# A change to a kernel

A Trainium2 kernel in Tile for eight cores. Each change is traced through the code before it is run; then its result is given, and at the end why.

## The inputs

From the reference program:

~~~python
D_MODEL = 1024
BATCH = 1
SEQ = 256
DEPTH = 2
N_EVEN = (DEPTH + 1) // 2
N_ODD = DEPTH // 2
A_QK_DIM = 64
A_V_DIM = 2 * A_QK_DIM
A_WIDTH = D_MODEL // 2
A_HEADS = A_WIDTH // A_V_DIM
ROPE_DIM = A_QK_DIM // 4
ROPE_THETA = 500000.0
Q_BLOCK = 128
B_WIDTH = D_MODEL // 2
B_HEADS = 8
B_HEAD_DIM = B_WIDTH // B_HEADS
CONV_WIDTH = 4
LRU_C = 8.0
IN_WIDTH = 3 * A_WIDTH + 2 * B_WIDTH
POOL_WINDOWS = (2, 4, 8, 16)
POOL_GROUPS = len(POOL_WINDOWS)
POOL_GROUP_DIM = D_MODEL // POOL_GROUPS
FFN_DIM = 2816
N_EXPERTS = 8
TOP_K = 2
EXPERT_DIM = 3584
NORM_EPS = 1e-6
SUBLN_EPS = 1e-5
kernel_name = "hybrid_diffattn_rglru_pool_moe"
~~~

The reference program's inputs, by name, type and shape, before any split over the cores:

~~~text
x: bfloat16 [1, 256, 1024]
ln_mix_even: bfloat16 [1, 1024]
w_in_even: bfloat16 [1, 1024, 2560]
lam_q1: bfloat16 [1, 64]
lam_k1: bfloat16 [1, 64]
lam_q2: bfloat16 [1, 64]
lam_k2: bfloat16 [1, 64]
subln_g: bfloat16 [1, 128]
conv_w: bfloat16 [1, 4, 512]
conv_b: bfloat16 [1, 512]
rg_wa: bfloat16 [1, 8, 64, 64]
rg_ba: bfloat16 [1, 8, 64]
rg_wx: bfloat16 [1, 8, 64, 64]
rg_bx: bfloat16 [1, 8, 64]
rg_lam: bfloat16 [1, 512]
w_out_even: bfloat16 [1, 1024, 1024]
ln_ffn_even: bfloat16 [1, 1024]
ffn_wg: bfloat16 [1, 1024, 2816]
ffn_wu: bfloat16 [1, 1024, 2816]
ffn_wd: bfloat16 [1, 2816, 1024]
ln_mix_odd: bfloat16 [1, 1024]
pool_w: bfloat16 [1, 4, 256, 256]
pool_scale: bfloat16 [1, 1024]
ln_ffn_odd: bfloat16 [1, 1024]
router_w: bfloat16 [1, 1024, 8]
moe_wg: bfloat16 [1, 8, 1024, 3584]
moe_wu: bfloat16 [1, 8, 1024, 3584]
moe_wd: bfloat16 [1, 8, 3584, 1024]
final_g: bfloat16 [1024]
~~~

## The kernel

This version passes the check below. Parts that the changes do not touch are left out, as marked.

~~~python
import ml_dtypes
import numpy as np
from concourse import bass, mybir
BF = mybir.dt.bfloat16
F16 = mybir.dt.float16
F32 = mybir.dt.float32
U32 = mybir.dt.uint32
ACTF = mybir.ActivationFunctionType
ALU = mybir.AluOpType
AXX = mybir.AxisListType.X
GROUPS = [list(range(8))]
ALLAX = ("core_a", "core_b", "hbm")
EPS = 1e-6
NS = 80
NO = 256 - NS
HO = NO // 2
DEPTH = 4
def input_shard_spec():
    return {
        "conv_w": (None, None, ALLAX),
        "conv_b": (None, ALLAX),
        "rg_wa": (None, ALLAX, None, None),
# ... lines 23 to 33 left out
    }
def _tables():
    bf = lambda a: a.astype(ml_dtypes.bfloat16)
    h16 = lambda a: a.astype(np.float16).view(ml_dtypes.bfloat16)
# ... lines 38 to 58 left out
def kernel(tc, ins, outs):
    nc = tc.nc
    out = outs[0]
    pid = nc.partition_id()
# ... lines 63 to 69 left out
    SYNC = mybir.DependencyInfo(mybir.DependencyClass.Sync, mybir.DependencyReason.DATA)
    NOSYNC = mybir.DependencyInfo(mybir.DependencyClass.NoSync, mybir.DependencyReason.DATA)
    bulk = []
    def bulk_dma(o, i):
        d = nc.sync.dma_start(out=o, in_=i)
        if len(bulk) >= DEPTH:
            tc.add_manual_dep(d.ins, bulk[-DEPTH].ins.name, SYNC, reason="bulk depth")
        bulk.append(d)
        return d
# ... lines 79 to 81 left out
    with const as cp, moe as mp, ps as pp:
        def bank(shape, dt=F32, name="b"):
            return pp.tile(shape, dt, name=name, tag="ps")
        def warm(src, n):
            w = bank([128] + list(src.shape[1:]), F32, "warm")
            for _ in range(n):
                nc.tensor.matmul(w[:], onesm[:], src, start=True, stop=True)
        ta = cp.tile([128, 384], BF, name="ta")
        ident = ta[:, 0:128]
        ident16 = ta[:, 128:256].bitcast(F16)
        upper = ta[:, 256:384]
        iota = cp.tile([128, 256], BF, name="iota")
        vb = cp.tile([128, 32], F32, name="vb")
        onesm = cp.tile([128, 128], BF, name="onesm")
        ones1 = cp.tile([128, 128], BF, name="ones1")
        pw = cp.tile([128, 4, 2, 256], BF, name="pw")
        pw16 = pw[:].bitcast(F16)
        rwf = cp.tile([128, 8, 8], F32, name="rwf")
        cf = cp.tile([128, 4, 32], F16, name="cf")
        h3T = cp.tile([128, 8, 32], F32, name="h3T")
        gateh = cp.tile([32, 8, 1], F32, name="gateh")
        wcol = cp.tile([128, 2, 1], F32, name="wcol")
        hA = cp.tile([128, 2, 1024], F16, name="hA")
        wc = mp.tile([128, 7, 2, 8, 512], BF, name="mw")
        epst = cp.tile([128, 2], F32, name="epst")
        nc.vector.memset(epst[:, 0:1], EPS)
        nc.vector.memset(epst[:, 1:2], 1e-5)
        lnt = cp.tile([128, 8], F32, name="lnt")
        nc.scalar.preload_act_table_set("natural_log_exp_and_others")
        def rsqrt(o, i, tmp, e=0):
            n = i.shape[0]
            nc.scalar.activation(tmp, i, ACTF.Ln, bias=epst[0:n, e : e + 1])
            nc.scalar.activation(o, tmp, ACTF.Exp, scale=-0.5)
        G_LFE, G_LMO, G_LFO, G_FIN = 0, 8, 16, 24
        early = tc.sbuf_pool(name="early", bufs=1)
        with early as ep:
            x = ep.tile([128, 2, 1024], BF, name="x", tag="S4b")
            xv = ins["x"][0].rearrange("(a p) d -> p a d", p=128)
            rows0 = ep.tile([8, 128], BF, name="rows0")
            rowsA = ep.tile([7, 128], BF, name="rowsA")
            rowsC = ep.tile([3, 128], BF, name="rowsC")
            rowsB = ep.tile([32, 128], BF, name="rowsB")
            prow = ep.tile([1, 1024], BF, name="prow", tag="S5")
            nc.vector.memset(onesm[:], 1.0 / 1024.0)
            ji = ep.tile([128, 384], mybir.dt.int32, name="ji", tag="S4")
            nc.gpsimd.iota(ji[:], [[1, 384]], base=-128, channel_multiplier=-1)
            jm = ep.tile([128, 384], BF, name="jm")
# ... lines 129 to 132 left out
            kcs = ep.tile([128, 2, 256], F16, name="kcs", tag="U1")
            qcs = ep.tile([128, 2, 128], F16, name="qcs")
# ... lines 135 to 139 left out
            win = ep.tile([128, 4, 8, 128], BF, name="win", tag="S8")
# ... lines 141 to 147 left out
            wax = ep.tile([64, 128], BF, name="wax")
# ... lines 149 to 152 left out
            rot16 = ep.tile([128, 128], F16, name="rot16")
# ... lines 154 to 158 left out
            mk = ep.tile([128, 256], BF, name="mk")
            nc.vector.tensor_scalar(mk[:], jm[:, bass.ds(128 - b128, 256)], 0.0, -1e30, ALU.is_gt, ALU.mult)
            nc.vector.tensor_scalar(upper, jm[:, 128:256], 0.0, None, ALU.is_gt)
            jr = ep.tile([128, 256], mybir.dt.int32, name="jr", tag="R1")
# ... lines 163 to 177 left out
            rwr = ep.tile([8, 1024], BF, name="rwr")
            nc.gpsimd.dma_start(out=rwr[:], in_=ins["router_w"][0].rearrange("(k p) e -> k (p e)", p=128))
            cfr = ep.tile([1, 128], F16, name="cfr")
# ... lines 181 to 183 left out
            woa = ep.tile([128, 4, 128], BF, name="woa")
            wor = ep.tile([128, 4, 128], BF, name="wor", tag="t1", bufs=2)
            nc.sync.dma_start(out=woa[:], in_=ins["w_out_even"][0, 0:512, :].rearrange("(h p) f -> p h f", p=128))
            nc.sync.dma_start(out=wor[:], in_=ins["w_out_even"][0, 512:1024, :].rearrange("(p j) f -> p j f", j=4))
            wgu = ep.tile([128, 8, 704], BF, name="wgu", tag="S11")
# ... lines 189 to 194 left out
            wdn = ep.tile([128, 3, 1024], BF, name="wdn")
# ... lines 196 to 204 left out
            ssq = ep.tile([128, 2], F32, name="ssq")
            rcol = ep.tile([128, 2], F32, name="rcol")
            junk = ep.tile([128, 2, 1024], BF, name="junk", tag="S4")
# ... lines 208 to 213 left out
            v0 = ep.tile([128, 8], F32, name="v0")
            nc.vector.tensor_copy(v0[:], pv0[:])
            rd = ep.tile([128, 2, 128], F16, name="rd")
            for a in range(2):
                nc.vector.tensor_scalar(rd[:, a, :], ident16, rcol[:, a : a + 1], None, ALU.mult)
            xT = ep.tile([128, 8, 256], F16, name="xT", tag="xT")
# ... lines 220 to 227 left out
            PE_ = {mybir.EngineType.PE}
            xb = ep.tile([64, 259], F16, name="xb")
            nc.gpsimd.memset(xb[:, 0:3], 0.0)
            gbs = ep.tile([128, 256], F32, name="gbs")
            gb = gbs[64:128, :]
            wj = ep.tile([64, 4, 128], F16, name="wj")
            cb16 = ep.tile([64, 1], F16, name="cb16")
            hb = ep.tile([128, 1], F32, name="hb")
            va = ep.tile([128, 7], F32, name="va")
            vc = ep.tile([128, 3], F32, name="vc")
            C_CB, C_LAM, C_BG = 4, 5, 6
            qs = ep.tile([128, 384], F16, name="qs", tag="U3")
            qc = ep.tile([128, 384], F16, name="qc", tag="U4")
            qkr = ep.tile([128, 384], F16, name="qkr")
            v = ep.tile([128, 2, 128], F16, name="v")
            lpr = ep.tile([128, 2], F32, name="lpr")
            onesf = ep.tile([128, 128], F32, name="onesf")
            nc.gpsimd.memset(lpr[:], 0.0)
            nc.gpsimd.memset(onesf[:], 1.0)
            lam4 = ep.tile([128, 4], F32, name="lam4")
            sg8 = ep.tile([128, 1], F32, name="sg8")
            mx = ep.tile([128, 12], F32, name="mx")
            pr = ep.tile([128, 2, 256], F16, name="pr")
            wt = ep.tile([128, 256], F16, name="wt")
            wT = ep.tile([128, 2, 128], F16, name="wT")
            on = ep.tile([128, 4], F32, name="on")
            oj = ep.tile([128, 128], F32, name="oj", tag="wTj")
            onb = ep.tile([128, 128], F16, name="onb")
            oT = ep.tile([128, 128], F16, name="oT")
            with tc.manual_schedule(engines=PE_):
# ... lines 258 to 306 left out
                plam = bank([128, 2], F32, "plam")
                nc.tensor.matmul(plam[:], onesf[:], lpr[:], start=True, stop=True)
                nc.scalar.activation(lam4[:, 0:2], plam[:], ACTF.Exp)
                nc.vector.tensor_tensor(lam4[:, 2:3], lam4[:, 1:2], lam4[:, 0:1], ALU.subtract)
                nc.vector.tensor_scalar(lam4[:, 3:4], lam4[:, 2:3], -0.2, None, ALU.add)
                nc.vector.reciprocal(mx[:, 6:8], mx[:, 4:6])
                nc.vector.scalar_tensor_tensor(mx[:, 8:9], mx[:, 4:5], mx[:, 7:8], lam4[:, 3:4], ALU.mult, ALU.mult)
                nc.vector.scalar_tensor_tensor(wt[:], pr[:, 1, :], mx[:, 8:9], pr[:, 0, :], ALU.mult, ALU.add)
                nc.gpsimd.tensor_scalar(mx[:, 9:10], mx[:, 6:7], float(1.0 / np.sqrt(128.0)), None, ALU.mult)
                pwt = bank([128, 2, 128], F16, "pwt")
# ... lines 317 to 320 left out
                for a in range(2):
                    nc.tensor.matmul(po[:], wT[:, a, :], v[:, a, :], start=a == 0, stop=a == 1)
                nc.scalar.activation(oj[:], po[:], ACTF.Square, scale=mx[:, 9:10], accum_out=on[:, 0:1])
                rsqrt(on[:, 1:2], on[:, 0:1], lnt[:, 2:3], 1)
                nc.vector.tensor_scalar(onb[:], po[:], on[:, 1:2], mx[:, 6:7], ALU.mult, ALU.mult)
                pot = bank([128, 128], F16, "pot")
                nc.tensor.transpose(pot[:], onb[:], ident16)
                oTi = nc.vector.tensor_scalar(oT[:], pot[:], sg8[:], None, ALU.mult)
            sp = ep.tile([64, 8], F32, name="sp")
            lamp = va[0:64, C_LAM : C_LAM + 1]
            nc.gpsimd.tensor_scalar(sp[:, 3:4], lamp, -1.0, None, ALU.mult)
            nc.vector.tensor_tensor(sp[:, 0:1], sp[:, 3:4], lamp, ALU.max)
            nc.scalar.activation(sp[:, 1:2], sp[:, 0:1], ACTF.Exp, scale=-1.0)
            nc.scalar.activation(sp[:, 2:3], sp[:, 1:2], ACTF.Ln, bias=1.0)
            nc.vector.tensor_scalar(sp[:, 4:5], sp[:, 3:4], 0.0, None, ALU.max)
            nc.gpsimd.tensor_tensor(sp[:, 4:5], sp[:, 4:5], sp[:, 2:3], ALU.add)
            nc.gpsimd.tensor_scalar(sp[:, 5:6], sp[:, 4:5], -8.0, None, ALU.mult)
            nc.gpsimd.tensor_scalar(sp[:, 6:7], sp[:, 4:5], -16.0, None, ALU.mult)
            eg = ep.tile([128, 256], F32, name="eg", tag="U2")
            nc.scalar.activation(eg[:], pg[:, 0:256], ACTF.Exp, scale=-1.0, bias=hb[:])
            nc.scalar.activation(eg[:], eg[:], ACTF.Ln, bias=1.0)
            tr = ep.tile([64, 256], F32, name="tr", tag="U5")
            nc.scalar.activation(tr[:], eg[0:64, :], ACTF.Exp, scale=-1.0)
            a2 = ep.tile([64, 256], F32, name="a2", tag="U6")
            nc.scalar.activation(a2[:], tr[:], ACTF.Exp, scale=sp[:, 6:7])
            ti = ep.tile([64, 256], F32, name="ti", tag="U7")
            nc.scalar.activation(ti[:], eg[64:128, :], ACTF.Exp, scale=-1.0)
            nc.scalar.activation(a2[:], a2[:], ACTF.Ln, bias=1.0, scale=-(1.0 - 2.0**-24))
            nc.scalar.activation(a2[:], a2[:], ACTF.Exp, scale=0.5)
            av = ep.tile([64, 256], F32, name="av", tag="U8")
            nc.scalar.activation(av[:], tr[:], ACTF.Exp, scale=sp[:, 5:6])
            xc = ep.tile([64, 256], F32, name="xc")
            nc.vector.tensor_scalar(xc[:], xb[:, 3:259], va[0:64, 3:4], va[0:64, C_CB : C_CB + 1], ALU.mult, ALU.add)
            for j in (2, 1, 0):
                nc.vector.scalar_tensor_tensor(xc[:], xb[:, j : j + 256], va[0:64, j : j + 1], xc[:], ALU.mult, ALU.add)
            nc.vector.tensor_tensor(ti[:], ti[:], xc[:], ALU.mult)
            nc.vector.tensor_tensor(ti[:], ti[:], a2[:], ALU.mult)
            hs = ep.tile([64, 256], F32, name="hs", tag="U9")
            nc.vector.tensor_tensor_scan(hs[:], av[:], ti[:], 0.0, ALU.mult, ALU.add)
            g2 = ep.tile([128, 256], F32, name="g2", tag="U10")
            gu_ = g2[64:128, :]
            nc.gpsimd.tensor_tensor(gu_, gb, gb, ALU.mult)
            nc.gpsimd.tensor_scalar(gu_, gu_, 0.044715, 1.0, ALU.mult, ALU.add)
            nc.gpsimd.tensor_tensor(gu_, gu_, gb, ALU.mult)
            nc.scalar.activation(gu_, gu_, ACTF.Exp, scale=-1.5957691216057308)
            nc.scalar.activation(gu_, gu_, ACTF.Ln, bias=1.0)
            nc.scalar.activation(gu_, gu_, ACTF.Exp, scale=-1.0)
            gg = ep.tile([64, 256], F32, name="gg", tag="R1")
            nc.vector.tensor_tensor(gg[:], gu_, gb, ALU.mult)
            rec = ep.tile([64, 256], BF, name="rec")
            nc.vector.tensor_tensor(rec[:], hs[:], gg[:], ALU.mult)
            recA = ep.tile([128, 4, 256], BF, name="recA")
            oA = ep.tile([128, 8, 128], F16, name="oA")
            with tc.collective(replica_groups=GROUPS, shared_outs=[recA[:], oA[:]], sems=2) as cc:
                i1 = cc.remote_dma_broadcast_einops(recA[:], rec[:], remote_sem=cc.sems[0], repeat="R (q j) f -> S (R q) j f", sizes={"j": 4})
                i2 = cc.remote_dma_broadcast_einops(oA[:], oT[:], remote_sem=cc.sems[1], repeat="R p f -> S p R f")
                cc.wait_inc(cc.sems[0], i1, acquire=[recA[:]])
                cc.wait_inc(cc.sems[1], i2, acquire=[oA[:]])
            pvb = bank([128, 32], BF, "pvb")
            nc.tensor.transpose(pvb[:], rowsB[:], ident[0:32, 0:32])
            vbi = nc.vector.tensor_copy(vb[:], pvb[:])
            tc.add_manual_dep(vbi.ins, oTi.ins.name, NOSYNC, reason="after attention")
            for k in range(8):
                if k % 2 == 0:
                    nc.vector.tensor_scalar(wgu16[:, k, :], wgu[:, k, :], vb[:, G_LFE + k : G_LFE + k + 1], None, ALU.mult)
                else:
                    nc.scalar.activation(wgu16[:, k, :], wgu[:, k, :], ACTF.Copy, scale=vb[:, G_LFE + k : G_LFE + k + 1])
            ppw = bank([128, 512], F32, "ppw0"), bank([128, 512], F32, "ppw1")
            for j in range(2):
                nc.tensor.matmul(ppw[j][:], ones1[0:1, :], prow[0:1, j * 512 : (j + 1) * 512], start=True, stop=True)
            pm = bank([128, 256], F32, "pm")
            with tc.manual_schedule(engines=PE_):
                for a in range(2):
                    nc.tensor.matmul(pm[:, a * 128 : (a + 1) * 128], x[:, a, bass.ds(pid * 128, 128)], ident, start=a == 0, stop=False)
                for j in range(4):
                    nc.tensor.matmul(pm[:], wor[:, j, :], recA[:, j, :], start=False, stop=False)
                for h in range(4):
                    nc.tensor.matmul(pm[:], woa[:, h, :], oA[:, 2 * h : 2 * h + 2, :], start=False, stop=h == 3)
            h1o = ep.tile([128, 256], BF, name="h1o")
            nc.vector.tensor_copy(h1o[:], pm[:])
            sqo = ep.tile([128, 256], BF, name="sqo", tag="R9")
            nc.scalar.activation(sqo[:], pm[:], ACTF.Square)
            psq = bank([1, 256], F32, "psq")
            nc.tensor.matmul(psq[:], onesm[:, 0:1], sqo[:], start=True, stop=True)
            sso = ep.tile([1, 256], F32, name="sso")
            ssi = nc.vector.tensor_copy(sso[:], psq[:])
            h1A = ep.tile([128, 8, 272], BF, name="h1A")
            ssA = ep.tile([8, 256], F32, name="ssA")
            nc.gpsimd.memset(h1A[:, :, 0:16], 0.0)
            h1v = h1A[:, :, 16:272]
            with tc.collective(replica_groups=GROUPS, shared_outs=[h1v, ssA[:]], sems=2) as cc:
                i1 = cc.remote_dma_broadcast_einops(h1v, h1o[:], remote_sem=cc.sems[0], repeat="R p f -> S p R f")
                i2 = cc.remote_dma_broadcast_einops(ssA[:], sso[:], remote_sem=cc.sems[1], repeat="R p f -> S (R p) f")
                warm(h1o[:], 18)
                cc.wait_inc(cc.sems[0], i1, acquire=[h1v])
                cc.wait_inc(cc.sems[1], i2, acquire=[ssA[:]])
            for g in range(4):
                for i in range(2):
                    pwi = nc.vector.scalar_tensor_tensor(pw16[:, g, i, :], pw[:, g, i, :], vb[:, G_LMO + 2 * g + i : G_LMO + 2 * g + i + 1],
                                                   ppw[g // 2][:, (g % 2) * 256 : (g % 2) * 256 + 256], ALU.mult, ALU.mult)
                    tc.add_manual_dep(pwi.ins, ssi.ins.name, NOSYNC, reason="after exchange 2")
            prw = bank([128, 8, 8], BF, "prw")
            for e in range(8):
                nc.tensor.transpose(prw[:, e, :], rwr[:].rearrange("k (p e) -> k e p", e=8)[:, e, :], ident[0:8, 0:8])
            pcf = bank([128, 128], F32, "pcf")
            nc.tensor.matmul(pcf[:], ones1[0:1, :], cfr[:], start=True, stop=True)
            nc.vector.tensor_copy(cf[:].rearrange("p a b -> p (a b)"), pcf[:])
            nc.vector.tensor_tensor(rwf[:], prw[:].rearrange("p e k -> p k e"), vb[:, G_LFO : G_LFO + 8].unsqueeze(2).to_broadcast([128, 8, 8]), ALU.mult)
            rb2 = ep.tile([128, 256], F32, name="rb2", tag="R1")
            hid = ep.tile([128, 3, 256], BF, name="hid")
            pgus = []
            thb = ep.tile([128, 3, 256], F32, name="thb", tag="xT")
            with tc.manual_schedule(engines=PE_):
                for f in range(3):
                    m = 128 if f < 2 else 96
                    pgu = bank([128, 2, 256], F32, f"pgu{f}")
                    pgus.append(pgu)
                    for s in range(2):
                        for k in range(8):
                            c0 = s * 352 + f * 128
                            nc.tensor.matmul(pgu[0:m, s, :], wgu16[:, k, c0 : c0 + m], h1A[:, k, 16:272], start=k == 0, stop=k == 7)
                    if f == 0:
                        prb = bank([128, 256], F32, "prb")
                        nc.tensor.matmul(prb[:], onesf[0:8, :], ssA[:], start=True, stop=True)
            nc.scalar.activation(rb2[:], prb[:], ACTF.Ln, bias=epst[:, 0:1])
            rbe = nc.scalar.activation(rb2[:], rb2[:], ACTF.Exp, scale=-0.5)
            tsil = nc.scalar.preload_act_table_set("silu_and_others")
            tc.add_manual_dep(tsil.ins, rbe.ins.name, NOSYNC, reason="table after norm")
            for f in range(3):
                m = 128 if f < 2 else 96
                t1 = ep.tile([128, 2, 256], F32, name=f"t1_{f}", tag="t1", bufs=2)
                for s in range(2):
# ... lines 453 to 455 left out
                tc.add_manual_dep(sil.ins, tsil.ins.name, NOSYNC, reason="table first")
                nc.vector.tensor_tensor(hid[0:m, f, :], th[0:m], t1[0:m, 1, :], ALU.mult)
            tln = nc.scalar.preload_act_table_set("natural_log_exp_and_others")
            tc.add_manual_dep(tln.ins, sil.ins.name, NOSYNC, reason="table after silu")
            es = ep.tile([128, 8, 8, 48], BF, name="es", tag="S8")
            nc.gpsimd.memset(es[:, 0, :, 0:16], 0.0)
            pds = [bank([128, 2, 256], F32, f"pd{i}") for i in range(4)]
            for dt_ in range(8):
                for f in range(2):
                    nc.tensor.matmul(pds[dt_ // 2][:, dt_ % 2, :], wdn[:, f, dt_ * 128 : (dt_ + 1) * 128], hid[:, f, :],
                                     start=f == 0 and dt_ % 2 == 0, stop=False)
            for i in range(4):
                for j in range(2):
                    dt_ = 2 * i + j
                    nc.tensor.matmul(pds[i][:, j, :], wdn[0:96, 2, dt_ * 128 : (dt_ + 1) * 128], hid[0:96, 2, :], start=False, stop=j == 1)
                pdv = pds[i][:].rearrange("p j (s t) -> p s j t", s=8)
                sl = slice(2 * i, 2 * i + 2)
                ev = (nc.vector.tensor_copy, nc.scalar.copy)
                ev[i % 2](es[:, :, sl, 16:48], pdv)
                evi = ev[1 - i % 2](es[:, 1:8, sl, 0:16], pdv[:, 0:7, :, 16:32])
            e3 = ep.tile([128, 8, 384], BF, name="e3", tag="S11")
            with tc.collective(replica_groups=GROUPS, shared_outs=[e3[:]], sems=1) as cc:
                i1 = cc.remote_dma_broadcast_einops(e3[:], es[:].rearrange("p s k t -> p s (k t)"), remote_sem=cc.sems[0],
                                                    rearrange="R p S f -> S p R f")
                warm(es[:, 0:4, 6:8, 16:48], 14)
                cc.wait_inc(cc.sems[0], i1, acquire=[e3[:]])
            sq2 = ep.tile([128, 8, 48], BF, name="sq2", tag="U4")
            h2s = ep.tile([128, 8, 48], F32, name="h2s", tag="U1")
            for hh in range(2):
                ks = slice(hh * 4, hh * 4 + 4)
                ph2 = bank([128, 4, 48], F32, f"ph2_{hh}")
                nc.tensor.matmul(ph2[:], ident, h1A[:, ks, bass.ds(pid * 32, 48)], start=True, stop=False)
                for r in range(8):
                    nc.tensor.matmul(ph2[:], ident, e3[:, r, hh * 192 : hh * 192 + 192], start=False, stop=r == 7)
# ... lines 490 to 494 left out
            r2 = ep.tile([128, 48], F32, name="r2")
            rsqrt(r2[:], pr2[:], r2[:])
            xn = ep.tile([128, 8, 48], F16, name="xn", tag="U3")
            nc.vector.tensor_tensor(xn[:], h2s[:], r2[:].unsqueeze(1).to_broadcast([128, 8, 48]), ALU.mult)
            ws = ep.tile([128, 8, 32], F16, name="ws", tag="U2")
            s2 = ep.tile([128, 6, 48], F16, name="s2", tag="U5")
            s4 = ep.tile([128, 4, 48], F16, name="s4", tag="U6")
            s8 = ep.tile([128, 2, 48], F16, name="s8", tag="U7")
# ... lines 503 to 511 left out
            dd = ep.tile([128, 8, 32], F16, name="dd", tag="U8")
# ... lines 513 to 519 left out
            sq3 = ep.tile([128, 8, 32], BF, name="sq3", tag="U9")
            nc.scalar.activation(sq3[:], h3T[:], ACTF.Square)
            h3g = ep.tile([128, 8, 32], BF, name="h3g", tag="U10")
# ... lines 523 to 533 left out
            t8 = ep.tile([32, 8], F32, name="t8")
            i8 = ep.tile([32, 8], U32, name="i8")
            i8f = ep.tile([32, 8], F32, name="i8f")
            gt = ep.tile([32, 4], F32, name="gt")
            oh = ep.tile([32, 2, 8], F32, name="oh")
            lg = ep.tile([32, 8], F32, name="lg")
            r3 = ep.tile([32, 1], F32, name="r3")
# ... lines 541 to 553 left out
            h3n = ep.tile([32, 1024], F16, name="h3n", tag="S4")
# ... lines 555 to 557 left out
            with tc.collective(replica_groups=GROUPS, shared_outs=[hA[:], wcol[:]], sems=2) as cc:
                i2 = cc.remote_dma_broadcast_einops(wcol[:], gateh[:], remote_sem=cc.sems[1], rearrange="R (q a) S v -> S (R q) a v", sizes={"a": 2})
                i1 = cc.remote_dma_broadcast_einops(hA[:], h3n[:], remote_sem=cc.sems[0], repeat="R (q a) d -> S (R q) a d", sizes={"a": 2})
                warm(h3g[:], 14)
                cc.wait_inc(cc.sems[0], i1, acquire=[hA[:]])
                cc.wait_inc(cc.sems[1], i2, acquire=[wcol[:]])
        late = tc.sbuf_pool(name="late", bufs=1, reuse_waits="tile")
        with late as lp:
            md_t = lp.tile([128, 4, 28, 256], BF, name="md")
# ... lines 567 to 569 left out
            mask = lp.tile([128, 2], BF, name="mask")
# ... lines 571 to 576 left out
            slot = lp.tile([128, 2], F32, name="slot")
            nc.vector.scalar_tensor_tensor(slot[:], ppos[:, 0:2], 1.0, mask[:], ALU.add, ALU.mult)
            more = lp.tile([1, 1], mybir.dt.int32, name="more")
# ... lines 580 to 582 left out
            ecs = [lp.tile([128, 8, n, 32], BF, name=f"ec{n}") for n in (6, 2)]
            sel = lp.tile([128, 2, NS], BF, name="sel")
            selg = lp.tile([128, 2, NS], F16, name="selg")
            for a in range(2):
                nc.vector.tensor_scalar(sel[:, a, :], iota[:, 1 : 1 + NS], slot[:, a : a + 1], None, ALU.is_equal)
            xg = lp.tile([128, 8, NS], F16, name="xg")
# ... lines 589 to 598 left out
            sh = lp.tile([128, 2, 8, 32], BF, name="sh")
            h3h = lp.tile([128, 2, 8, 32], BF, name="h3h")
            hid2 = lp.tile([128, 28, NS], BF, name="hid2")
            lsilu = None
            for i in range(14):
# ... lines 604 to 610 left out
                th2 = lp.tile([128, 192], F32, name=f"th2_{i}", tag="th2", bufs=3)
# ... lines 612 to 614 left out
                if i == 2:
# ... lines 616 to 620 left out
                    G = lp.tile([NS, 256], F16, name="G")
                    nc.vector.tensor_copy(G[:].rearrange("n (p a) -> n a p", a=2), pG[:])
            selo = lp.tile([128, 2, NO], F16, name="selo")
            slo = lp.tile([128, 2], F32, name="slo")
            xo = ecs[0][:].rearrange("p s n t -> p (s n t)")[:, 0 : 8 * NO].bitcast(F16).rearrange("p (k n) -> p k n", k=8)
            Go = sh[0:HO].bitcast(F16).rearrange("p h k t -> p h (k t)")
            ARMS = (mybir.EngineType.PE, mybir.EngineType.DVE, mybir.EngineType.Activation)
            crowd = nc.values_load(more[:], min_val=0, max_val=1)
            with tc.If(crowd != 0, preferred_fallthrough_block=False):
                if True:
                    if True:
                        nc.vector.tensor_scalar(slo[:], slot[:], float(-NS), None, ALU.add)
                        for a in range(2):
                            nc.vector.tensor_scalar(selo[:, a, :], iota[:, 1 : 1 + NO], slo[:, a : a + 1], None, ALU.is_equal)
# ... lines 635 to 650 left out
                        pyo = [bank([HO, 2, 256], F32, f"pyo{i}") for i in range(4)]
                        zl, zr = ecO[:, 0, 0:HO], ecO[:, 0:2, :]
                        for i in range(4):
                            nc.tensor.matmul(pyo[i][:], zl, zr, start=True, stop=False)
                        wst = hA[:].rearrange("p a d -> p (a d)").bitcast(BF).rearrange("p (s k f) -> p s k f", s=2, k=8)
                        mst = (ecs[1][:].rearrange("p s n t -> p (s n t)").rearrange("p (q d) -> p q d", q=2),
                               xg[:].rearrange("p k n -> p (k n)")[:, 0:512].bitcast(BF).rearrange("p (q d) -> p q d", q=2))
                        wcv = wc[:].rearrange("p j s k f -> p (j s k f)")
                        with tc.For_i(0, 28) as f:
                            fj = f >> 2
                            fj.max_val = min(fj.max_val, 6)
                            nc.vector.tensor_copy(wst.rearrange("p s k f -> p (s k) f"),
                                                  wc[:, bass.ds(fj, 1), :, :, bass.ds((f & 3) * 128, 128)].rearrange("p j s k f -> p (j s k) f"))
                            for q2 in range(2):
                                nc.vector.tensor_copy(mst[q2], md_t[:, 2 * q2 : 2 * q2 + 2, bass.ds(f, 1), :].rearrange("p q f d -> p (q f) d"))
                            for s in range(2):
                                for k in range(8):
                                    nc.tensor.matmul(pmv[:, s, :], wst[:, s, k, :], xo[:, k, :], start=k == 0, stop=k == 7)
                            tho = lp.tile([128, 192], F32, name="tho", tag="th2", bufs=3)
                            nc.scalar.activation(tho[:, 0:NO], pmv[:, 0], ACTF.Silu)
                            ho = h3h[:, 0].rearrange("p k t -> p (k t)")
                            nc.vector.tensor_tensor(ho[:, 0:NO], tho[:, 0:NO], pmv[:, 1], ALU.mult)
                            for h in range(2):
                                for q2 in range(2):
                                    nc.tensor.matmul(pyo[2 * h + q2][:], ho[:, h * HO : (h + 1) * HO], mst[q2], start=False, stop=False)
                        for i in range(4):
                            nc.tensor.matmul(pyo[i][:], zl, zr, start=False, stop=True)
                        yo = wc[0:HO, 0, 0].rearrange("p k f -> p (k f)")[:, 0:2048].bitcast(F16).rearrange("p (h d) -> p h d", h=2)
                        for h in range(2):
                            for q2 in range(2):
                                nc.vector.tensor_copy(yo[:, h, q2 * 512 : (q2 + 1) * 512], pyo[2 * h + q2][:].rearrange("n q d -> n (q d)"))
                        for k in range(8):
                            pco = pmo[:, 0, :]
                            for h in range(2):
                                nc.tensor.matmul(pco, yo[:, h, k * 128 : (k + 1) * 128], Go[:, h, :], start=h == 0, stop=h == 1)
                            nc.vector.tensor_copy(ecO[:, k, :], pco)
            tc.no_sync_barrier()
            ptab = nc.scalar.preload_act_table_set("natural_log_exp_and_others")
            tc.add_manual_dep(ptab.ins, lsilu.ins.name, NOSYNC, reason="table after silu")
            e5s = [lp.tile([128, 8, n * 32], BF, name=f"e5_{n}") for n in (6, 2)]
            sq4 = sh[:, 0]
            h4g = sh[:, 1]
            nc.vector.tensor_copy(h3h[:, 0], h3T[:])
            nc.vector.tensor_tensor(h3h[:, 1], h3T[:], h3h[:, 0], ALU.subtract)
            pyq = {}
            def down(q, f0, f1):
                if f0 == 0:
                    pyq[q] = [bank([128, NS], F32, f"py2_{q}{j}") for j in range(2)]
                for f in range(f0, f1):
                    for j in range(2):
                        nc.tensor.matmul(pyq[q][j][:], md_t[:, q, f, j * 128 : (j + 1) * 128], hid2[:, f, :], start=f == 0, stop=f == 27)
            def evac(q):
                yT = lp.tile([128, 2, NS], F16, name=f"yT{q}", tag="yT", bufs=2)
                nc.vector.tensor_copy(yT[:, 0, :], pyq[q][0][:])
                nc.scalar.copy(yT[:, 1, :], pyq[q][1][:])
                return yT
            def flip(q, yT):
                y = lp.tile([NS, 2, 128], F16, name=f"y{q}", tag="y", bufs=2)
                for j in range(2):
                    pyt = bank([NS, 128], F16, f"pyt{q}{j}")
                    nc.tensor.transpose(pyt[:], yT[:, j, :], ident16)
                    (nc.vector.tensor_copy, nc.scalar.copy)[j](y[:, j, :], pyt[:])
                return y
            def down_direct(q, f0, f1, st):
                if f0 == 0:
                    st.append(bank([NS, 256], F32, f"py2_{q}"))
                for f in range(f0, f1):
                    nc.tensor.matmul(st[0][:], hid2[:, f, :], md_t[:, q, f, :], start=f == 0, stop=f == 27)
            def place(q, y):
                pc = [bank([128, 256], F32, f"pc{q}{j}") for j in range(2)]
                o = ecs[q // 3]
                for j in range(2):
                    nc.tensor.matmul(pc[j][:], ident, ecO[:, 2 * q + j, :], start=True, stop=False)
                    nc.tensor.matmul(pc[j][:], y[:, j, :], G[:], start=False, stop=True)
                    ev = (nc.vector.tensor_copy, nc.scalar.copy)[j]
                    ev(o[:, :, (q % 3) * 2 + j, :], pc[j][:].rearrange("p (s t) -> p s t", s=8))
            def sums(h, cc, inc):
                d0, n = (0, 6) if h == 0 else (6, 2)
                ds_ = slice(d0, d0 + n)
                ph4 = bank([128, n, 32], F32, f"ph4_{h}")
                for j in range(2):
                    nc.tensor.matmul(ph4[:], ident, h3h[:, j, ds_], start=j == 0, stop=False)
                cc.wait_inc(cc.sems[h], inc, acquire=[e5s[h][:]])
                for r in range(8):
                    nc.tensor.matmul(ph4[:], ident, e5s[h][:, r, :], start=False, stop=r == 7)
                nc.scalar.activation(sq4[:, ds_], ph4[:], ACTF.Square)
                nc.vector.tensor_tensor(h4g[:, ds_], ph4[:], vb[:, G_FIN + d0 : G_FIN + d0 + n].unsqueeze(2).to_broadcast([128, n, 32]), ALU.mult)
            def norm(h, pr4, pt4):
                for k in range(*((0, 6) if h == 0 else (6, 8))):
                    nc.tensor.matmul(pr4[:], sq4[:, k, :], onesm[:, 0:1], start=k == 0, stop=k == 7)
                for k in range(*((0, 6) if h == 0 else (6, 8))):
                    nc.tensor.transpose(pt4[k // 4][:, k % 4, :], h4g[:, k, :], ident)
            with tc.collective(replica_groups=GROUPS, shared_outs=[e[:] for e in e5s], sems=2) as cc:
                incs = []
                def send(h):
                    incs.append(cc.remote_dma_broadcast_einops(e5s[h][:], ecs[h][:].rearrange("p s k t -> p s (k t)"), remote_sem=cc.sems[h],
                                                               rearrange="R p S f -> S p R f"))
                with tc.manual_schedule(engines={mybir.EngineType.PE}):
# ... lines 749 to 764 left out
                    y3 = lp.tile([NS, 2, 128], F16, name="y3")
                    nc.vector.tensor_copy(y3[:].rearrange("n j d -> n (j d)"), st[0][:])
                    place(3, y3)
                    send(1)
                    pr4 = bank([32, 1], F32, "pr4")
                    pt4 = [bank([32, 4, 128], BF, f"pt4{h}") for h in range(2)]
                    sums(0, cc, incs[0])
                    norm(0, pr4, pt4)
                    warm(h3h[:, 0], 6)
                    sums(1, cc, incs[1])
                    norm(1, pr4, pt4)
            r4 = lp.tile([32, 1], F32, name="r4")
            ln4 = nc.scalar.activation(lnt[0:32, 4:5], pr4[:], ACTF.Ln, bias=epst[0:32, 0:1])
            tc.add_manual_dep(ln4.ins, ptab.ins.name, NOSYNC, reason="table first")
            nc.scalar.activation(r4[:], lnt[0:32, 4:5], ACTF.Exp, scale=-0.5)
            fo = [lp.tile([32, 512], BF, name=f"fo{h}") for h in range(2)]
            nc.vector.tensor_scalar(fo[0][:], pt4[0][:].rearrange("p k f -> p (k f)"), r4[:], None, ALU.mult)
            nc.scalar.activation(fo[1][:], pt4[1][:].rearrange("p k f -> p (k f)"), ACTF.Copy, scale=r4[:])
            fA = [lp.tile([128, 2, 512], BF, name=f"fA{h}") for h in range(2)]
            with tc.collective(replica_groups=GROUPS, shared_outs=[f[:] for f in fA], sems=2) as cc:
                incs = [cc.remote_dma_broadcast_einops(fA[h][:], fo[h][:], remote_sem=cc.sems[h],
                                                       repeat="R (q a) d -> S (R q) a d", sizes={"a": 2}) for h in range(2)]
                for h in range(2):
                    cc.wait_inc(cc.sems[h], incs[h], acquire=[fA[h][:]])
            ov = out[0].rearrange("(p a) d -> p a d", a=2)
            for h in range(2):
                (nc.sync, nc.scalar)[h].dma_start(out=ov[:, :, h * 512 : h * 512 + 512], in_=fA[h][:])
~~~

## The check

Each version is built for the chip and then run in the instruction-level simulator with its race detector on. The run must end, and the outputs must be finite and agree with the reference within bounds. A version can fail by a data race, a semaphore race, a deadlock, NaN or inf, wrong values, a read of memory that it has not written, or a refusal by the build. The simulator fills memory that was never written with NaN and refuses most reads of bytes that still belong to an earlier tile. Tile gives a tile its slot at its first write; tiles of one tag take their slots in the order in which the code first writes them, while other ready work may be reordered; a deadlock over slots is found when the kernel is built.

## Change 1, to the kernel above

~~~diff
--- before.py
+++ after.py
@@ -371,49 +371,48 @@
             nc.vector.tensor_tensor(rec[:], hs[:], gg[:], ALU.mult)
             recA = ep.tile([128, 4, 256], BF, name="recA")
             oA = ep.tile([128, 8, 128], F16, name="oA")
-            with tc.collective(replica_groups=GROUPS, shared_outs=[recA[:], oA[:]], sems=2) as cc:
+            h1A = ep.tile([128, 8, 272], BF, name="h1A")
+            ssA = ep.tile([8, 256], F32, name="ssA")
+            nc.gpsimd.memset(h1A[:, :, 0:16], 0.0)
+            h1v = h1A[:, :, 16:272]
+            with tc.collective(replica_groups=GROUPS, shared_outs=[recA[:], oA[:], h1v, ssA[:]], sems=4) as cc:
                 i1 = cc.remote_dma_broadcast_einops(recA[:], rec[:], remote_sem=cc.sems[0], repeat="R (q j) f -> S (R q) j f", sizes={"j": 4})
                 i2 = cc.remote_dma_broadcast_einops(oA[:], oT[:], remote_sem=cc.sems[1], repeat="R p f -> S p R f")
                 cc.wait_inc(cc.sems[0], i1, acquire=[recA[:]])
                 cc.wait_inc(cc.sems[1], i2, acquire=[oA[:]])
-            pvb = bank([128, 32], BF, "pvb")
-            nc.tensor.transpose(pvb[:], rowsB[:], ident[0:32, 0:32])
-            vbi = nc.vector.tensor_copy(vb[:], pvb[:])
-            tc.add_manual_dep(vbi.ins, oTi.ins.name, NOSYNC, reason="after attention")
-            for k in range(8):
-                if k % 2 == 0:
-                    nc.vector.tensor_scalar(wgu16[:, k, :], wgu[:, k, :], vb[:, G_LFE + k : G_LFE + k + 1], None, ALU.mult)
-                else:
-                    nc.scalar.activation(wgu16[:, k, :], wgu[:, k, :], ACTF.Copy, scale=vb[:, G_LFE + k : G_LFE + k + 1])
-            ppw = bank([128, 512], F32, "ppw0"), bank([128, 512], F32, "ppw1")
-            for j in range(2):
-                nc.tensor.matmul(ppw[j][:], ones1[0:1, :], prow[0:1, j * 512 : (j + 1) * 512], start=True, stop=True)
-            pm = bank([128, 256], F32, "pm")
-            with tc.manual_schedule(engines=PE_):
-                for a in range(2):
-                    nc.tensor.matmul(pm[:, a * 128 : (a + 1) * 128], x[:, a, bass.ds(pid * 128, 128)], ident, start=a == 0, stop=False)
-                for j in range(4):
-                    nc.tensor.matmul(pm[:], wor[:, j, :], recA[:, j, :], start=False, stop=False)
-                for h in range(4):
-                    nc.tensor.matmul(pm[:], woa[:, h, :], oA[:, 2 * h : 2 * h + 2, :], start=False, stop=h == 3)
-            h1o = ep.tile([128, 256], BF, name="h1o")
-            nc.vector.tensor_copy(h1o[:], pm[:])
-            sqo = ep.tile([128, 256], BF, name="sqo", tag="R9")
-            nc.scalar.activation(sqo[:], pm[:], ACTF.Square)
-            psq = bank([1, 256], F32, "psq")
-            nc.tensor.matmul(psq[:], onesm[:, 0:1], sqo[:], start=True, stop=True)
-            sso = ep.tile([1, 256], F32, name="sso")
-            ssi = nc.vector.tensor_copy(sso[:], psq[:])
-            h1A = ep.tile([128, 8, 272], BF, name="h1A")
-            ssA = ep.tile([8, 256], F32, name="ssA")
-            nc.gpsimd.memset(h1A[:, :, 0:16], 0.0)
-            h1v = h1A[:, :, 16:272]
-            with tc.collective(replica_groups=GROUPS, shared_outs=[h1v, ssA[:]], sems=2) as cc:
-                i1 = cc.remote_dma_broadcast_einops(h1v, h1o[:], remote_sem=cc.sems[0], repeat="R p f -> S p R f")
-                i2 = cc.remote_dma_broadcast_einops(ssA[:], sso[:], remote_sem=cc.sems[1], repeat="R p f -> S (R p) f")
+                pvb = bank([128, 32], BF, "pvb")
+                nc.tensor.transpose(pvb[:], rowsB[:], ident[0:32, 0:32])
+                vbi = nc.vector.tensor_copy(vb[:], pvb[:])
+                tc.add_manual_dep(vbi.ins, oTi.ins.name, NOSYNC, reason="after attention")
+                for k in range(8):
+                    if k % 2 == 0:
+                        nc.vector.tensor_scalar(wgu16[:, k, :], wgu[:, k, :], vb[:, G_LFE + k : G_LFE + k + 1], None, ALU.mult)
+                    else:
+                        nc.scalar.activation(wgu16[:, k, :], wgu[:, k, :], ACTF.Copy, scale=vb[:, G_LFE + k : G_LFE + k + 1])
+                ppw = bank([128, 512], F32, "ppw0"), bank([128, 512], F32, "ppw1")
+                for j in range(2):
+                    nc.tensor.matmul(ppw[j][:], ones1[0:1, :], prow[0:1, j * 512 : (j + 1) * 512], start=True, stop=True)
+                pm = bank([128, 256], F32, "pm")
+                with tc.manual_schedule(engines=PE_):
+                    for a in range(2):
+                        nc.tensor.matmul(pm[:, a * 128 : (a + 1) * 128], x[:, a, bass.ds(pid * 128, 128)], ident, start=a == 0, stop=False)
+                    for j in range(4):
+                        nc.tensor.matmul(pm[:], wor[:, j, :], recA[:, j, :], start=False, stop=False)
+                    for h in range(4):
+                        nc.tensor.matmul(pm[:], woa[:, h, :], oA[:, 2 * h : 2 * h + 2, :], start=False, stop=h == 3)
+                h1o = ep.tile([128, 256], BF, name="h1o")
+                nc.vector.tensor_copy(h1o[:], pm[:])
+                sqo = ep.tile([128, 256], BF, name="sqo", tag="R9")
+                nc.scalar.activation(sqo[:], pm[:], ACTF.Square)
+                psq = bank([1, 256], F32, "psq")
+                nc.tensor.matmul(psq[:], onesm[:, 0:1], sqo[:], start=True, stop=True)
+                sso = ep.tile([1, 256], F32, name="sso")
+                ssi = nc.vector.tensor_copy(sso[:], psq[:])
+                i1 = cc.remote_dma_broadcast_einops(h1v, h1o[:], remote_sem=cc.sems[2], repeat="R p f -> S p R f")
+                i2 = cc.remote_dma_broadcast_einops(ssA[:], sso[:], remote_sem=cc.sems[3], repeat="R p f -> S (R p) f")
                 warm(h1o[:], 18)
-                cc.wait_inc(cc.sems[0], i1, acquire=[h1v])
-                cc.wait_inc(cc.sems[1], i2, acquire=[ssA[:]])
+                cc.wait_inc(cc.sems[2], i1, acquire=[h1v])
+                cc.wait_inc(cc.sems[3], i2, acquire=[ssA[:]])
             for g in range(4):
                 for i in range(2):
                     pwi = nc.vector.scalar_tensor_tensor(pw16[:, g, i, :], pw[:, g, i, :], vb[:, G_LMO + 2 * g + i : G_LMO + 2 * g + i + 1],
@@ -687,6 +686,8 @@
             tc.no_sync_barrier()
             ptab = nc.scalar.preload_act_table_set("natural_log_exp_and_others")
             tc.add_manual_dep(ptab.ins, lsilu.ins.name, NOSYNC, reason="table after silu")
+            fA = [lp.tile([128, 2, n], BF, name=f"fA{n}") for n in (768, 258)]
+            fo = [lp.tile([32, n], BF, name=f"fo{n}") for n in (768, 258)]
             e5s = [lp.tile([128, 8, n * 32], BF, name=f"e5_{n}") for n in (6, 2)]
             sq4 = sh[:, 0]
             h4g = sh[:, 1]
@@ -720,10 +721,15 @@
                 pc = [bank([128, 256], F32, f"pc{q}{j}") for j in range(2)]
                 o = ecs[q // 3]
                 for j in range(2):
-                    nc.tensor.matmul(pc[j][:], ident, ecO[:, 2 * q + j, :], start=True, stop=False)
-                    nc.tensor.matmul(pc[j][:], y[:, j, :], G[:], start=False, stop=True)
-                    ev = (nc.vector.tensor_copy, nc.scalar.copy)[j]
-                    ev(o[:, :, (q % 3) * 2 + j, :], pc[j][:].rearrange("p (s t) -> p s t", s=8))
+                    oj_ = o[:, :, (q % 3) * 2 + j, :]
+                    pcj = pc[j][:].rearrange("p (s t) -> p s t", s=8)
+                    if q == 3:
+                        nc.tensor.matmul(pc[j][:], ident, ecO[:, 2 * q + j, :], start=True, stop=False)
+                    nc.tensor.matmul(pc[j][:], y[:, j, :], G[:], start=q < 3, stop=True)
+                    if q == 3:
+                        (nc.vector.tensor_copy, nc.scalar.copy)[j](oj_, pcj)
+                    else:
+                        nc.vector.tensor_tensor(oj_, pcj, ecO[:, 2 * q + j, :].rearrange("p (s t) -> p s t", s=8), ALU.add)
             def sums(h, cc, inc):
                 d0, n = (0, 6) if h == 0 else (6, 2)
                 ds_ = slice(d0, d0 + n)
@@ -739,8 +745,8 @@
                 for k in range(*((0, 6) if h == 0 else (6, 8))):
                     nc.tensor.matmul(pr4[:], sq4[:, k, :], onesm[:, 0:1], start=k == 0, stop=k == 7)
                 for k in range(*((0, 6) if h == 0 else (6, 8))):
-                    nc.tensor.transpose(pt4[k // 4][:, k % 4, :], h4g[:, k, :], ident)
-            with tc.collective(replica_groups=GROUPS, shared_outs=[e[:] for e in e5s], sems=2) as cc:
+                    nc.tensor.transpose(pt4[2 if k > 5 else k // 4][:, k % 2 if k > 5 else k % 4, :], h4g[:, k, :], ident)
+            with tc.collective(replica_groups=GROUPS, shared_outs=[e[:] for e in e5s + fA], sems=4) as cc:
                 incs = []
                 def send(h):
                     incs.append(cc.remote_dma_broadcast_einops(e5s[h][:], ecs[h][:].rearrange("p s k t -> p s (k t)"), remote_sem=cc.sems[h],
@@ -767,25 +773,32 @@
                     place(3, y3)
                     send(1)
                     pr4 = bank([32, 1], F32, "pr4")
-                    pt4 = [bank([32, 4, 128], BF, f"pt4{h}") for h in range(2)]
+                    pt4 = [bank([32, n, 128], BF, f"pt4{h}") for h, n in enumerate((4, 2, 2))]
                     sums(0, cc, incs[0])
                     norm(0, pr4, pt4)
-                    warm(h3h[:, 0], 6)
+                    nc.vector.tensor_copy(fo[0][:, 0:512], pt4[0][:].rearrange("p k f -> p (k f)"))
+                    nc.scalar.copy(fo[0][:, 512:768], pt4[1][:].rearrange("p k f -> p (k f)"))
+                    def gather(h):
+                        return cc.remote_dma_broadcast_einops(fA[h][:], fo[h][:], remote_sem=cc.sems[2 + h],
+                                                              repeat="R (q a) d -> S (R q) a d", sizes={"a": 2})
+                    g0 = gather(0)
+                    warm(h3h[:, 0], 3)
                     sums(1, cc, incs[1])
                     norm(1, pr4, pt4)
-            r4 = lp.tile([32, 1], F32, name="r4")
-            ln4 = nc.scalar.activation(lnt[0:32, 4:5], pr4[:], ACTF.Ln, bias=epst[0:32, 0:1])
-            tc.add_manual_dep(ln4.ins, ptab.ins.name, NOSYNC, reason="table first")
-            nc.scalar.activation(r4[:], lnt[0:32, 4:5], ACTF.Exp, scale=-0.5)
-            fo = [lp.tile([32, 512], BF, name=f"fo{h}") for h in range(2)]
-            nc.vector.tensor_scalar(fo[0][:], pt4[0][:].rearrange("p k f -> p (k f)"), r4[:], None, ALU.mult)
-            nc.scalar.activation(fo[1][:], pt4[1][:].rearrange("p k f -> p (k f)"), ACTF.Copy, scale=r4[:])
-            fA = [lp.tile([128, 2, 512], BF, name=f"fA{h}") for h in range(2)]
-            with tc.collective(replica_groups=GROUPS, shared_outs=[f[:] for f in fA], sems=2) as cc:
-                incs = [cc.remote_dma_broadcast_einops(fA[h][:], fo[h][:], remote_sem=cc.sems[h],
-                                                       repeat="R (q a) d -> S (R q) a d", sizes={"a": 2}) for h in range(2)]
-                for h in range(2):
-                    cc.wait_inc(cc.sems[h], incs[h], acquire=[fA[h][:]])
+                nc.vector.tensor_copy(fo[1][:, 0:256], pt4[2][:].rearrange("p k f -> p (k f)"))
+                ln4 = nc.scalar.activation(lnt[0:32, 4:5], pr4[:], ACTF.Ln, bias=epst[0:32, 0:1])
+                tc.add_manual_dep(ln4.ins, ptab.ins.name, NOSYNC, reason="table first")
+                nc.scalar.activation(fo[1][:, 256:258].bitcast(F32), lnt[0:32, 4:5], ACTF.Exp, scale=-0.5)
+                g1 = gather(1)
+                cc.wait_inc(cc.sems[2], g0, acquire=[fA[0][:]])
+                cc.wait_inc(cc.sems[3], g1, acquire=[fA[1][:]])
+            ob = [wc[:, 1 + a, 0].rearrange("p k f -> p (k f)")[:, 0:1024] for a in range(2)]
             ov = out[0].rearrange("(p a) d -> p a d", a=2)
-            for h in range(2):
-                (nc.sync, nc.scalar)[h].dma_start(out=ov[:, :, h * 512 : h * 512 + 512], in_=fA[h][:])
+            for a in range(2):
+                r4 = fA[1][:, a, 256:258].bitcast(F32)
+                nc.vector.tensor_scalar(ob[a][:, 0:768], fA[0][:, a, :], r4, None, ALU.mult)
+                if a == 0:
+                    nc.vector.tensor_scalar(ob[a][:, 768:1024], fA[1][:, a, 0:256], r4, None, ALU.mult)
+                else:
+                    nc.scalar.activation(ob[a][:, 768:1024], fA[1][:, a, 0:256], ACTF.Copy, scale=r4)
+                (nc.sync, nc.scalar)[a].dma_start(out=ov[:, a, :], in_=ob[a])
~~~

### Trace

1. Diff, hunk by hunk.
- Hunk 1: collectives 1 and 2 become one with `sems=4`. `h1A` and `ssA` are created earlier and the pad memset moves up. The `pvb` to `ssi` code moves inside the block, and exchange 2 uses `cc.sems[2]` and `cc.sems[3]`.
- Hunk 2: `fA` and `fo` are created earlier with widths 768 and 258.
- Hunk 3: in `place`, q<3 adds `ecO` on VectorE; q==3 keeps the identity matmul.
- Hunk 4: `norm` sends k=6,7 to a third `pt4` bank. The last two collectives become one with `sems=4`.
- Hunk 5: `fo[0]` is copied unscaled and gathered early, and the warm count goes from 6 to 3. `fo[1]` carries 256 columns plus an fp32 norm factor. Scaling happens after the gather into `ob`, which lies in `wc`, and the output goes out by row parity.

2. Exchange 2 in the merged block. Can a peer write `h1v` before this core's bytes are ready? `shared_outs=[recA[:], oA[:], h1v, ssA[:]]` declares all four buffers at entry. `h1A` has its own default tag and no earlier holder is printed. The local memset touches columns 0:16, remote writes touch 16:272, so the bytes are disjoint. The first readers, `h1A[:, k, 16:272]` and `ssA[:]`, follow the two waits in code.

3. Semaphores there. Waits pair as sems[0] with the `recA` increment, [1] with `oA`, [2] with `h1v`, [3] with `ssA`. The names `i1` and `i2` are rebound only after their first waits, so each wait gets its own value. No semaphore has two streams. The removed second entry guarded only `h1v` and `ssA`, which the first entry now names. No cycle appears: `pm` needs `recA` and `oA`, whose sends need only `rec` and `oT`, and `h1o` needs `pm`.

4. PSUM order in hunk 1. First writes remain `pvb`, `ppw0`, `ppw1`, `pm`, `psq`, warm. The moved block changes only in indentation, so the slot sequence is unchanged.

5. Space for hunk 2, bytes per partition. `fA` goes from 4096 to 3072+1032=4104; `fo` from 2048 to 1536+516=2052; `r4` (4) goes. Net is +8, or about +32 if each tile rounds to 32 bytes.
Large printed terms: `wc` 114688, `md` 57344, const about 11776, together 183808 of about 212,800, leaving about 29,000.
Late tiles: `ecs` 4096, `sel`+`selg` 640, `xg` 1280, `sh`+`h3h` 2048, `hid2` 4480, `th2` 2304, `G` 512, `selo` 704, `e5s` 4096, `yT` 640, `y` 1024, `y3` 512, `fo` 2052, `fA` 4104, small ones about 128: 28620.
That leaves a few hundred bytes, but `ecO` is in lines left out, so the total cannot be closed. A growth of 8 to 32 bytes gives no shown overflow; some risk remains.

6. `place`, q=0, j=0. The `y` matmul has `start=q < 3`, so True, and `stop=True`: a complete group in its own bank. Then `tensor_tensor(oj_, pcj, ecO..., ALU.add)`. Shapes: `o[:, :, 0, :]` is [128,8,32], `pcj` is [128,8,32], and `ecO`'s 256 columns become [128,8,32]. One input is in PSUM; the Trainium skill's PSUM page allows a VectorE instruction one tensor input from there, and `ecO` is in SBUF since TensorE already read it as a moving operand. Start partitions are all 0. At q=2, j=1 the index is 5, the last of the six. At q=3 the identity matmul opens with start=True, the `y` matmul has start=False, and the index goes 0 and 1 in `ecs[1]`. Who fills `ecO` when the `If` is not taken is in lines left out, but the old code read the same slice unconditionally at the same place.

7. `norm` indices. k=0..3 goes to `pt4[0]` at 0..3; k=4,5 to `pt4[1]` at 0,1; k=6,7 to `pt4[2]` at 0,1. Sizes 4, 2, 2 hold them. The transposes share no bank with the open `pr4` sum, which matters because a 2-byte transpose clears a bank's bits. With `pt4[1]` complete after `norm(0)`, its early copy reads only written slots.

8. Slot deadlock with an extra bank? First writes after `pc31` are `ph4_0`, `pr4`, `pt40`, `pt41`, warm, `ph4_1`, `pt42`: seven tiles. PSUM has 8 banks, each such tile fits one, and the `ps` depth is in lines left out. `pr4` lives to the end; `pt40`, `pt41` are freed by the copies into `fo[0]`, which need nothing later than `norm(0)`. `ph4_0` is freed by the Square and the product in `sums`. So even with fewer slots the waits clear in order, as long as `pr4`, `ph4_1` and `pt42` fit at once.

9. Cross-core order in the last block. Could `g0` block a send that a peer needs? `send(0)` lies in the left-out lines (its increment is used as `incs[0]`), `send(1)` precedes `sums(0)`, and `g0` needs `fo[0]`, hence every core's first send only. `g1` needs `fo[1]`, hence every core's second send. Neither depends on a gather, so no cycle forms. Sems 0 to 3 each have one stream: `remote_sem=cc.sems[2 + h]` is matched by waits on [2] with `g0` and [3] with `g1`.

10. Are all bytes of `fo` written? `fo[0]`: VectorE 0:512, ScalarE 512:768. `fo[1]`: VectorE 0:256 from `pt4[2]`, and ScalarE 256:258 as one fp32. The fp32 starts at byte 512. In `fA[1]` with a=1 it starts at 516+512=1028, a multiple of 4. The bf16 copy moves bits unchanged, so the pair reassembles into the same fp32. `ln4` keeps its edge on `ptab`, and Exp follows through `lnt`.

11. Row mapping and values. Core R's row 2q+a goes to partition 16R+q, slot a, so token 2p+a, matching `"(p a) d -> p a d"`. The scale travels with its row. Column d: 0:768 comes from k=0..5, 768:1024 from k=6,7. Formerly bf16 `h4g` was transposed, scaled and rounded; now it is copied exactly, then scaled and rounded, so the rounding is the same.

12. `ob` in `wc`. `wc[:, 1 + a, 0]` is [128,8,512], flattened to 4096 columns, first 1024 taken; a=0 and a=1 are in different j slices. `wc` belongs to `mp`, still open here. Could a pending read of `wc` be overwritten? The expert matmuls feed `hid2`, and the `If` body's dynamic copies precede `no_sync_barrier`; write-after-read on the same tile is tracked. Every column is written before the DMA: 0:768 then 768:1024. ScalarE's `scale=r4` is a [128,1] pointer operand, legal, and Copy needs no different table here by the earlier use with `vb`.

13. Weighing. No step leads to a failure. The riskiest new access is the fp32 factor read at `fA[1][:, a, 256:258].bitcast(F32)`, closed by `cc.wait_inc(cc.sems[3], g1, acquire=[fA[1][:]])` and the aligned offset in step 10. Residual doubt lies in the tight late pool and in builder rules for four semaphores or a 258-wide broadcast, on which nothing printed gives a refusal. The forecast is that the version passes.

Verdict before the run: it passes the check (chance of passing: 82 in 100).

### Result

The version produced NaN or inf.

~~~text
concourse.bass_interp.WorkerFailure: Worker process crashed during simulation: 1 (exit code 1), 5 (exit code 1)
Worker 1 raised bass_rust.NonfiniteError: fo258_1625 has 1 nan elements, 0.012112403100775194%
(The other workers' errors are in this exception's `raised`, and on stderr.)
~~~

## Trying a fix

The message names worker 1 (crashed: 1 and 5) and tile `fo258`, with one NaN at 0.0121 percent. `fo[1]` is [32, 258], 8256 bf16 elements, and 1/8256 is that figure. The change writes an fp32 factor through `fo[1][:, 256:258].bitcast(F32)`; `gather(1)` then reads the tile as bf16. The factor's low 16 bits are mantissa, and where bits 7 to 14 are all ones with a nonzero rest below, they read as a bf16 NaN. Over 256 rows about two such patterns are expected. Step 10 checked that the bytes are written and aligned and that the bits reassemble, not what they read as in bf16. A repair must send two real bf16 numbers: the rounded factor and its remainder, summed in fp32 after the gather. One bf16 alone would lose precision. The printed fp16 bitcasts are safe: a finite fp16 pattern is finite as bf16.

~~~diff
--- before.py
+++ after.py
@@ -789,5 +789,7 @@
                 ln4 = nc.scalar.activation(lnt[0:32, 4:5], pr4[:], ACTF.Ln, bias=epst[0:32, 0:1])
                 tc.add_manual_dep(ln4.ins, ptab.ins.name, NOSYNC, reason="table first")
-                nc.scalar.activation(fo[1][:, 256:258].bitcast(F32), lnt[0:32, 4:5], ACTF.Exp, scale=-0.5)
+                nc.scalar.activation(lnt[0:32, 5:6], lnt[0:32, 4:5], ACTF.Exp, scale=-0.5)
+                nc.vector.tensor_copy(fo[1][:, 256:257], lnt[0:32, 5:6])
+                nc.vector.tensor_tensor(fo[1][:, 257:258], lnt[0:32, 5:6], fo[1][:, 256:257], ALU.subtract)
                 g1 = gather(1)
                 cc.wait_inc(cc.sems[2], g0, acquire=[fA[0][:]])
@@ -796,5 +798,6 @@
             ov = out[0].rearrange("(p a) d -> p a d", a=2)
             for a in range(2):
-                r4 = fA[1][:, a, 256:258].bitcast(F32)
+                r4 = lnt[:, 6 + a : 7 + a]
+                nc.vector.tensor_tensor(r4, fA[1][:, a, 256:257], fA[1][:, a, 257:258], ALU.add)
                 nc.vector.tensor_scalar(ob[a][:, 0:768], fA[0][:, a, :], r4, None, ALU.mult)
                 if a == 0:
~~~

Columns 256 and 257 now hold a finite bf16 factor and a finite remainder, so every element sent is finite. Their fp32 sum differs from the factor by about 2^-17 of it, far below the final bf16 rounding. The scratch columns 5 to 7 of `lnt` already exist, so the late pool does not grow; any left-out use of them is ordered by tile tracking. What remains is a fault after the second gather, in `ob` or the output, that the crash may have hidden. Chance of passing: 85 in 100.

The patched version passed the check.

The run confirms that two finite bf16 numbers remove the NaN; the patched version was not run on a chip. It cures the fault and keeps the early gather, giving up the exact fp32 factor. "about two such patterns are expected" is wrong: 256 × 254/65536 is about one. For "printed fp16 bitcasts are safe", `hA` and `xg` hold bf16 in fp16 tiles, so that reason does not cover them; that they are read through bf16 views does. "A repair must send two real bf16 numbers" is too strict: a broadcast between F32 tiles, like that of `gateh` into `wcol`, would also keep the factor from being read as bf16.

## Why change 1 failed

The message's percentage counts bf16 elements, so finiteness was judged in bf16, the dtype of the tile and of the view that `gather(1)` sends; the passing run agrees. Before the change the factor stayed in the F32 tile `r4` and scaled the rows before they were sent.

On a chip only the checker objects: source and destination dtypes agree, so by the Trainium skill's DMA page the transfer is a copy, and `r4` reads the fp32 back.

The trace in hindsight. Step 10 went wrong. It says "The bf16 copy moves bits unchanged, so the pair reassembles into the same fp32." That is true of the bytes, but the step asked only whether they are written, aligned and preserved. It assumed that a `bitcast(F32)` view is also what the check looks at when `gather(1)` reads the bytes.

Splitting the factor there into a high and a low half would have shown 254 NaN patterns for the low half and 256 draws, so failure was more likely than not: 1 − (1 − 254/65536)^256 is about 0.63 if the low bits are spread evenly.

Step 13 named the read of this factor's gathered copy in `fA[1]` as the riskiest access, not its store into `fo[1]`, then closed it by the wait and the alignment, neither of which bears on dtype. Its residual doubt went to space and builder rules instead.

To carry over. When a change packs an fp32 value into a bf16 tile through `bitcast`, ask what its low half reads as in the dtype of each view through which it is later read, since this simulator can find a NaN there; a rounded bf16 value and its bf16 remainder are both real numbers and stay finite.
